# A change to a kernel

A Trainium2 kernel in raw Bass. Each change is traced through the code before it is run; then its result is given, and at the end why.

## The inputs

From the reference program:

~~~python
D_MODEL = 2048
BATCH = 1
SEQ = 256
DEPTH = 1
N_META = 16
BLOCK = 128
PAD = BLOCK - N_META
EPS = 1e-6
NEG = -1e30
FOX_HEADS = 8
FOX_HEAD_DIM = D_MODEL // 16
FOX_WIDTH = FOX_HEADS * FOX_HEAD_DIM
CONV_CH = D_MODEL // 2
CONV_K = 3
GLA_HEADS = 4
GLA_DK = D_MODEL // 16
GLA_DV = D_MODEL // 8
GLA_RANK = 16
GLA_TAU = 16.0
D_FF = D_MODEL * 11 // 4
MLP_CONV_K = 3
SPLIT_SIZES = (FOX_WIDTH, FOX_WIDTH, FOX_WIDTH, FOX_HEADS,
               CONV_CH, CONV_CH, CONV_CH,
               GLA_HEADS * GLA_DK, GLA_HEADS * GLA_DK, GLA_HEADS * GLA_DV, GLA_HEADS * GLA_DV, GLA_RANK,
               D_MODEL, D_MODEL, D_MODEL)
N_IN = sum(SPLIT_SIZES)
SPLIT_POINTS = tuple(sum(SPLIT_SIZES[:i + 1]) for i in range(len(SPLIT_SIZES) - 1))
FOX_F_START = 3 * FOX_WIDTH
kernel_name = 'hybrid_fox_shortconv_gla_block'
_drawn_inputs = setup_inputs
def setup_inputs(seed: int = 0) -> dict:
    key = jax.random.key(seed)
    ks = jax.random.split(key, 20)
    def nrm(k, shape, scale):
        return jax.random.normal(k, shape, jnp.float32) * scale
    w_in = nrm(ks[3], (DEPTH, D_MODEL, N_IN), D_MODEL ** -0.5)
    w_in = w_in.at[:, :, FOX_F_START:FOX_F_START + FOX_HEADS].multiply(0.1)
    return {
        'x': nrm(ks[0], (BATCH, SEQ, D_MODEL), 1.0),
        'meta_tokens': nrm(ks[1], (N_META, D_MODEL), 1.0),
        'norm1_g': 1.0 + nrm(ks[2], (DEPTH, D_MODEL), 0.1),
        'w_in': w_in,
        'fox_b_f': 3.0 + nrm(ks[4], (DEPTH, FOX_HEADS), 0.1),
        'gate_b': nrm(ks[5], (DEPTH, 3 * D_MODEL), 0.01),
        'conv_w': nrm(ks[6], (DEPTH, CONV_K, CONV_CH), CONV_K ** -0.5),
        'gla_w_g2': nrm(ks[7], (DEPTH, GLA_RANK, GLA_HEADS * GLA_DK), GLA_RANK ** -0.5),
        'gla_b_g': nrm(ks[8], (DEPTH, GLA_HEADS * GLA_DK), 0.1),
        'gla_norm_g': 1.0 + nrm(ks[9], (DEPTH, GLA_HEADS * GLA_DV), 0.1),
        'w_a_o': nrm(ks[10], (DEPTH, FOX_WIDTH, D_MODEL), FOX_WIDTH ** -0.5),
        'w_b_o': nrm(ks[11], (DEPTH, CONV_CH, D_MODEL), CONV_CH ** -0.5),
        'w_c_o': nrm(ks[12], (DEPTH, GLA_HEADS * GLA_DV, D_MODEL), (GLA_HEADS * GLA_DV) ** -0.5),
        'w_o': nrm(ks[13], (DEPTH, D_MODEL, D_MODEL), D_MODEL ** -0.5),
        'norm2_g': 1.0 + nrm(ks[14], (DEPTH, D_MODEL), 0.1),
        'w_up': nrm(ks[15], (DEPTH, D_MODEL, 2 * D_FF), D_MODEL ** -0.5),
        'mlp_conv_w': nrm(ks[16], (DEPTH, MLP_CONV_K, 2 * D_FF), MLP_CONV_K ** -0.5),
        'w_down': nrm(ks[17], (DEPTH, D_FF, D_MODEL), D_FF ** -0.5),
        'final_norm_g': 1.0 + nrm(ks[18], (D_MODEL,), 0.1),
    }
def setup_inputs(seed=0):
    import zlib
    import numpy as np
    out = dict(_drawn_inputs(seed))
    spreads = {}
    factors = {'fox_b_f': 50.656, 'gate_b': 24.155, 'gla_b_g': 4.522}
    for name, (base, spread) in spreads.items():
        noise = np.random.default_rng([zlib.crc32(name.encode()), seed]).standard_normal(out[name].shape)
        drawn = base * np.exp(spread * noise) if base else spread * noise
        out[name] = __import__('jax').numpy.asarray(drawn.astype(out[name].dtype))
    for name, factor in factors.items():
        out[name] = (out[name] * factor).astype(out[name].dtype)
    return out
~~~

## The kernel

This version passes the check below. Parts that the changes do not touch are left out, as marked.

~~~python
from contextlib import ExitStack
import concourse.bass as bass
from concourse import mybir
ALU = mybir.AluOpType
ACT = mybir.ActivationFunctionType
F32 = mybir.dt.float32
F32R = mybir.dt.float32r
AX_X = mybir.AxisListType.X
P = 128
EPS = 1e-6
NEG = -1e30
SLOTS = 4
# ... lines 13 to 41 left out
def hybrid_layer(nc, x, meta_tokens, norm1_g, w_in, fox_b_f, gate_b, conv_w, gla_w_g2, gla_b_g,
                 gla_norm_g, w_a_o, w_b_o, w_c_o, w_o, norm2_g, w_up, mlp_conv_w, w_down,
                 final_norm_g, out):
    _, SEQ, D = x.shape
    META = meta_tokens.shape[0]
    T = META + SEQ
# ... lines 48 to 52 left out
    GH = GK // P
    GV = w_c_o.shape[1]
# ... lines 55 to 70 left out
    DV = GV // GH
    assert META == 4 * SB and SEQ == 2 * P and FW == CH == GV == 8 * P and DV == 2 * P and CONV_K == 3
# ... lines 73 to 91 left out
    BLK = 32
    VTOK_DMAS = (P // BLK) * (1 + P // BLK)
    GV_DMAS = VTOK_DMAS
    PT_DMAS = (P // BLK) * (2 + P // BLK)
    DK = KJ * COLS // DCOLS
    DQ = FT // DK
    BR_SET, BR_PER = (0, 0), (4, 4)
# ... lines 99 to 101 left out
    GT_SET = tuple(BR_SET[s] + BR.trips * BR_PER[s] for s in range(2))
# ... lines 103 to 105 left out
    with ExitStack() as ctx:
        def sem(name):
            return ctx.enter_context(nc.semaphore(name))
# ... lines 109 to 111 left out
        ps = ctx.enter_context(nc.psum_tensor("ps", [P, 8, 512], F32))
        AUX = [ps[:, 4 + b, :] for b in range(4)]
# ... lines 114 to 169 left out
        blockd = sb("blockd", [P, T], F32, brt)
        every = sb("every", [P, P + SB], F32, brt)
        lmask = sb("lmask", [P, NA + NB], F32, brt)
        fv = sb("fv", [P, 2, T], F32, brt)
# ... lines 174 to 177 left out
        gvm = spare[:, 5 * P:5 * P + 3 * BLK].rearrange("p (g x) -> p g x", x=BLK)
# ... lines 179 to 182 left out
        fvm = sb("fvm", [P, 2, BLK], F32, brt)
# ... lines 184 to 186 left out
        sch = sb("sch", [BLK, 2, BLK], F32, brt)
# ... lines 188 to 192 left out
        eb = sb("eb", [P, T], F32, gates)
# ... lines 194 to 200 left out
        gvt = gvk[:, 0:4, :].rearrange("p g v -> p (g v)").rearrange("p (c v) -> p c v", c=2)
        gvt0 = gvk0[:, 0:2, :].rearrange("p g v -> p (g v)")
        kdtok, kdtok0 = gvk[:, 4, :], gvk0[:, 2, :]
        state = sb("state", [P, 2, DV], F32, brt)
        cc, ch = fv[:, :, 0:NC], fk[:, :, 0:NC]
        gr = gv[:, :, 0:NQ]
        fvb = gv[:].rearrange("p h t -> p (h t)")[:, 0:2 * SEQ].rearrange("p (h t) -> p h t", h=2)
# ... lines 208 to 216 left out
        att = sc[:, 0, 0:T]
        ptm = sb("ptm", [P, 2, 2, BLK], F32, late)
# ... lines 219 to 243 left out
        H2T_DMAS = 2 * (P // BLK) ** 2
# ... lines 245 to 253 left out
        set_free = [sem("set0_free"), sem("set1_free")]
        vec = sem("vec")
        x_in = [sem(f"x_in{c}") for c in range(4)]
        xa_in, xa_ps, xa_copied, wg2_in = sem("xa_in"), sem("xa_ps"), sem("xa_copied"), sem("wg2_in")
        g1_in, g1_ps, g1_ok = sem("g1_in"), sem("g1_ps"), sem("g1_ok")
        narrow_in, narrow_ok = sem("narrow_in"), sem("narrow_ok")
        par_in = sem("par_in")
        small_in = sem("small_in")
        sp_turn = sem("sp_turn")
        const_set, mask_step = sem("const_set"), sem("mask_step")
        narrow_zero = sem("narrow_zero")
        par_t, par_ok = sem("par_t"), sem("par_ok")
        xt_ps, xt_copied, xt_odd_copied, x_squared = sem("xt_ps"), sem("xt_copied"), sem("xt_odd_copied"), sem("x_squared")
        warm_set, pads_zero = sem("warm_set"), sem("pads_zero")
        msum_ps, stat_inv, stat_root, diag_ready, rs1_ps, rs1_ready = (
            sem(n) for n in ("msum_ps", "stat_inv", "stat_root", "diag_ready", "rs1_ps", "rs1_ready"))
        sel_ready = sem("sel_ready")
        xg_hi, xg_lo = sem("xg_hi"), sem("xg_lo")
        narrow_ps, nrw_ready, f_abs = sem("narrow_ps"), sem("nrw_ready"), sem("f_abs")
        z_ps, z_abs, z_min, z_exp, z_log, f_log = (sem(n) for n in ("z_ps", "z_abs", "z_min", "z_exp", "z_log", "f_log"))
        gate_ready = sem("gate_ready")
        b_ready = sem("b_ready")
        c_ready, ctok_ps, ctok_copied = sem("c_ready"), sem("ctok_ps"), sem("ctok_copied")
        bh_ready, eb_ready = sem("bh_ready"), sem("eb_ready")
        tri_sub, off_sub, tri_exp, off_exp = sem("tri_sub"), sem("off_sub"), sem("tri_exp"), sem("off_exp")
# ... lines 279 to 285 stand in the diff
        crow_out, crep_in, cmask_step, cmask_ready, fvb_ready, vtok_in, score_ps = sem("crow_out"), sem("crep_in"), sem("cmask_step"), sem("cmask_ready"), sem("fvb_ready"), sem("vtok_in"), sem("score_ps")
        smax_ready, p_exp, p_ready, ptb_ready, pt_in, pv_ps = (sem(n) for n in ("smax_ready", "p_exp", "p_ready", "ptb_ready", "pt_in", "pv_ps"))
        r_silu, oc_full, oc_hi, oa_hi, oa_lo, ob_full, ob_hi, bo_lo = (sem(n) for n in ("r_silu", "oc_full", "oc_hi", "oa_hi", "oa_lo", "ob_full", "ob_hi", "bo_lo"))
        mix_full, mix_hi, mix_lo = sem("mix_full"), sem("mix_hi"), sem("mix_lo")
        h2_hi, h2_lo, h2_squared, h2sq_sum = (sem(n) for n in ("h2_hi", "h2_lo", "h2_squared", "h2sq_sum"))
        r2_ps, r2_step, r2_inv, r2_root = sem("r2_ps"), sem("r2_step"), sem("r2_inv"), sem("r2_root")
        gate_conv, gate_silu, act_full, act_hi, act_lo = (sem(n) for n in ("gate_conv", "gate_silu", "act_full", "act_hi_ok", "act_lo_ok"))
        gf_in, h2b_ready, h2t_in, y_squared, y_gained = (sem(n) for n in ("gf_in", "h2b_ready", "h2t_in", "y_squared", "y_gained"))
        fst_inv, fst_root, fst_ready, y_scaled, y_scaled_act, y_out = (
            sem(n) for n in ("fst_inv", "fst_root", "fst_ready", "y_scaled", "y_scaled_act", "y_out"))
        last_ps, last_sum, last_squared, most_ps, most_sum = (sem(n) for n in ("last_ps", "last_sum", "last_squared", "most_ps", "most_sum"))
        def panel(buf, s):
            return buf[:, s, :].rearrange("p (j n) -> p j n", j=KJ)
        def wide(buf, s):
            return buf[:, s, :].rearrange("p (j n) -> p j n", n=DCOLS)
        def part(ph, i, q, buf):
            at = DPAD + ph.slot(q) * KJ * COLS - (DAT if ph is DN and i * DN.n + q >= SLOTS else 0)
            return buf[:, at:at + KJ * COLS]
        def streamed(i, q, buf):
            return part(DN, i, q, buf).rearrange("p (j n) -> p j n", n=DCOLS)
        def store(eng, g, b):
            eng.dma_start(out[0, b * P:(b + 1) * P, g * DCOLS:(g + 1) * DCOLS], ybuf[:, g, b, :]).then_inc(y_out, 16)
        def tiles(buf, s, j, n):
# ... lines 309 to 324 left out
        def _(sp):
# ... lines 326 to 378 left out
            for i in range(DN.trips):
                for q in range(DN.n):
# ... lines 381 to 387 left out
                    if i == 0 and q == SLOTS:
                        sp.wait_ge(set_free[1], DN_SET[1])
# ... lines 390 to 395 left out
        def _(pool):
# ... lines 397 to 407 left out
            masks = [(blocks(blockd[:, 0:META], 1, SB), META // SB, SB, SB),
                     (blocks(blockd[:, META:T], 2, SB), P // SB, SB, SB)]
# ... lines 410 to 446 left out
            pool.wait_ge(ctok_copied, 1)
            for i in range(BR.trips):
# ... lines 449 to 457 left out
                for vb in range(P // BLK):
                    own = slice(vb * BLK, (vb + 1) * BLK)
                    nc.gpsimd.dma_start(gvk0[0:META, :, own], gvm[vb * BLK:vb * BLK + META, :, :]).then_inc(gvt_in, 16)
                    for tb in range(P // BLK):
                        rows = slice(tb * BLK, (tb + 1) * BLK)
                        nc.gpsimd.dma_start(gvk[rows, :, own], gvb[own, :, rows]).then_inc(gvt_in, 16)
                pool.wait_ge(fvb_ready, i + 1)
                if i > 0:
                    pool.wait_ge(pv_ps, i)
                for fb in range(P // BLK):
                    own = slice(fb * BLK, (fb + 1) * BLK)
                    nc.gpsimd.dma_start(vtok0[0:META, :, own], fvm[fb * BLK:fb * BLK + META, :, :]).then_inc(vtok_in, 16)
                    for tb in range(P // BLK):
                        nc.gpsimd.dma_start(vtok[tb * BLK:(tb + 1) * BLK, :, own],
                                            fvb[own].rearrange("p h (c t) -> p (h c) t", c=2)[:, :, tb * BLK:(tb + 1) * BLK]
                                            ).then_inc(vtok_in, 16)
                pool.wait_ge(crep_in, 32 * (i + 1))
                pool.wait_ge(st1_ready, i + 1)
                parts = ((P, 0, T, ctok[:, 1, :]), (P, T, META + P, ctok[:, 0, :]), (QM, T + META + P, META, ctok0[:]))
                for h in range(2):
                    for rows, at, keys, own in parts:
                        ins = nc.gpsimd.tensor_scalar(cmask[0:rows, h, at:at + keys], crep[0:rows, h, 0:keys], -1.0,
                                                      own[0:rows, 2 * i + h:2 * i + h + 1], ALU.mult, ALU.add)
# ... lines 481 to 490 left out
                for qb in range(P // BLK):
                    rows, at = slice(qb * BLK, (qb + 1) * BLK), QM + qb * BLK
                    for c in range(2):
                        nc.gpsimd.dma_start(pt0[0:META, :, at + c * P:at + c * P + BLK],
                                            ptm[qb * BLK:qb * BLK + META, :, c, :]).then_inc(pt_in, 16)
                    for kb in range(P // BLK):
                        keys = slice(kb * BLK, (kb + 1) * BLK)
                        nc.gpsimd.dma_start(six[0][keys, :, rows], six[1][rows, :, keys]).then_inc(pt_in, 16)
            for g in range(NG):
                pool.wait_ge(h2b_ready, 4 * g + 4)
                for b in range(2):
                    for fb in range(P // BLK):
                        for tb in range(P // BLK):
                            at = b * P + tb * BLK
                            rows = ybuf[tb * BLK:(tb + 1) * BLK, g, b, :].rearrange("p (n f) -> p n f", f=P)
                            nc.gpsimd.dma_start(rows[:, :, fb * BLK:(fb + 1) * BLK],
                                                h2b[fb * BLK:(fb + 1) * BLK, :, at:at + BLK]).then_inc(h2t_in, 16)
# ... lines 508 to 513 left out
        def _(act):
# ... lines 515 to 577 left out
                    act.wait_ge(z_abs, 1)
                    nc.scalar.activation(lall[:], lall[:], ACT.Exp, scale=-1.0).then_inc(z_exp, 1)
                if q == 9:
                    act.wait_ge(z_exp, 1)
                    nc.scalar.activation(flog[:], flog[:], ACT.Ln, bias=ones[0:FH, 0:1]).then_inc(f_log, 1)
                    nc.scalar.activation(lall[:], lall[:], ACT.Ln, bias=ones[:, 0:1]).then_inc(z_log, 1)
            def mixers(i, q):
                if q == 0:
                    act.wait_ge(b_ready, i + 1)
                    nc.scalar.activation(bh[:], ball[:, bass.ds(i, 1), :].rearrange("p a t -> p (a t)"),
                                         ACT.Copy, scale=1.0 / 16).then_inc(bh_ready, 1)
                    act.wait_ge(bh_ready, i + 1)
                    nc.scalar.activation(eb[:], bh[:], ACT.Exp).then_inc(eb_ready, 1)
                if q == 3:
                    act.wait_ge(tri_sub, i + 1)
                    nc.scalar.activation(tri[:], tri[:], ACT.Exp).then_inc(tri_exp, 1)
                if q == 4:
                    act.wait_ge(off_sub, i + 1)
                    nc.scalar.activation(qk[:, :, META:T], qk[:, :, META:T], ACT.Abs)
                    nc.scalar.activation(qk[:, LV - 2:LV, 0:META], qk[:, LV - 2:LV, 0:META], ACT.Abs).then_inc(off_abs, 1)
                    nc.scalar.activation(kd[:], kd[:], ACT.Exp, scale=-1.0)
                    act.wait_ge(off_abs, i + 1)
# ... lines 600 to 608 stand in the diff
                        ins = nc.scalar.activation(on[:, e, :], AUX[1 + 2 * e][:, Q0:T], ACT.Copy,
                                                   scale=par[:, bass.ds(i * 2 + (GN + e), 1)])
                    ins.then_inc(go_copied, 1)
                if q == 21:
                    act.wait_ge(gstat_inv, i + 1)
                    nc.scalar.activation(rstd[:, 0:NQ], rinv[:, 0:NQ], ACT.Sqrt).then_inc(gstat_root, 1)
                if i == 0 and q == 5:
                    act.wait_ge(ctok_ps, 1)
                    nc.scalar.copy(ctok[:].rearrange("p b h -> p (b h)"), AUX[3][:, 0:2 * FH])
                    nc.scalar.copy(ctok0[:], AUX[3][0:QM, 2 * FH:3 * FH]).then_inc(ctok_copied, 1)
                if q in (22, 23):
                    h = q - 22
                    act.wait_ge(smax_ready, i * 2 + (h + 1))
                    for part, rows, t in attention_parts(h):
                        ins = nc.scalar.activation(part, part, ACT.Exp,
                                                   bias=nmax[0:rows, h, t:t + 1], accum_out=psum_row[0:rows, h, t:t + 1])
                    ins.then_inc(p_exp, 1)
                if q == 25:
                    act.wait_ge(set_free[1], i * BR_PER[1] + (BR_SET[1] + 4))
                    nc.scalar.activation(sil[:], gr, ACT.Silu).then_inc(r_silu, 1)
                if q == 28:
                    act.wait_ge(oc_full, i + 1)
# ... lines 631 to 649 left out
            def gate_trip(i, first):
                for q in range(GT.n):
# ... lines 652 to 656 left out
                    if q in (3, 7, 11):
                        g = q // 4
                        act.wait_ge(set_free[g % 2], i * 3 + (GT_SET[g % 2] + (1 + g // 2)))
# ... lines 660 to 669 left out
            with act.Fori(0, WO.trips) as i:
                for q in range(WO.n):
                    round_panel(WO, i, q + LOOK)
                    if q % 4 == 3:
                        pair = q // 4
                        act.wait_ge(set_free[pair], i + (WO_SET[pair] + 1))
# ... lines 676 to 696 left out
            def down_trip(i):
                for q in range(DN.n):
# ... lines 699 to 703 left out
                    if q % DQ == DQ - 1 and g < NG - 1:
                        for b in range(2):
                            act.wait_ge(set_free[g % 2], DN_SET[g % 2] + 2 * (g // 2) + b + 1)
# ... lines 707 to 736 left out
        def _(dve):
            chain = [0, 0, 0]
            def link(ins):
                chain[2] += 1
                ins.then_inc(vec, 1)
# ... lines 742 to 759 left out
            def root_step(i, n):
                link(nc.vector.tensor_tensor(newt[:, 0:n], rstd[:, 0:n], rstd[:, 0:n], ALU.mult))
                linked(i)
                link(nc.vector.scalar_tensor_tensor(out=newt[:, 0:n], in0=newt[:, 0:n], scalar=-0.5, in1=var[:, 0:n],
                                                    op0=ALU.mult, op1=ALU.mult))
                linked(i)
                link(nc.vector.scalar_tensor_tensor(out=rstd[:, 0:n], in0=newt[:, 0:n], scalar=1.5, in1=rstd[:, 0:n],
                                                    op0=ALU.add, op1=ALU.mult))
                linked(i)
            def evacuate(dst, ph, i, q, st, n, a=0):
# ... lines 770 to 772 left out
                nc.vector.tensor_tensor(dst, acc, r, ALU.mult).then_inc(set_free[st], 1)
# ... lines 774 to 777 left out
            nc.vector.tensor_reduce(fsel[:], ident[:].rearrange("p (j r) -> p r j", r=NWC)[:, 0:FH, :], AX_X, ALU.add).then_inc(sel_ready, 1)
            nc.vector.tensor_reduce(msel[:], ident[:].rearrange("p (c m) -> p m c", m=META), AX_X, ALU.add).then_inc(sel_ready, 1)
# ... lines 780 to 782 left out
            link(nc.vector.memset(every[:], 0.0))
            linked(0)
            link(nc.vector.memset(subs(every[:])[:, :, 0:1], 1.0))
# ... lines 786 to 796 left out
            for c in range(4):
# ... lines 798 to 803 left out
                if c == 1:
                    dve.wait_ge(msum_ps, 1)
                    link(nc.vector.tensor_copy(sst[0:META, 3, 2:3], ps[0:META, 3, 0:1]))
            def first_branch(q):
                if q == 2:
                    linked(0)
                    dve.wait_ge(x_squared, 3)
                    link(nc.vector.tensor_scalar(sst[:, 0, 0:2], ssq[:, 0:2], 1.0 / D, EPS, ALU.mult, ALU.add))
                    link(nc.vector.tensor_scalar(sst[:, 0, 2:3], sst[:, 3, 2:3], 1.0 / D, EPS, ALU.mult, ALU.add))
                    linked(0)
                    nc.vector.reciprocal(sst[:, 1, :], sst[:, 0, :]).then_inc(stat_inv, 1)
                if q == 3:
                    dve.wait_ge(stat_root, 1)
                    link(nc.vector.tensor_tensor(sst[:, 4, :], sst[:, 2, :], sst[:, 2, :], ALU.mult))
                    linked(0)
                    link(nc.vector.scalar_tensor_tensor(out=sst[:, 4, :], in0=sst[:, 4, :], scalar=-0.5, in1=sst[:, 0, :],
                                                        op0=ALU.mult, op1=ALU.mult))
                    linked(0)
                    link(nc.vector.scalar_tensor_tensor(out=sst[:, 2, :], in0=sst[:, 4, :], scalar=1.5, in1=sst[:, 2, :],
                                                        op0=ALU.add, op1=ALU.mult))
# ... lines 824 to 835 left out
                if q == 6:
                    dve.wait_ge(z_ps, 2)
                    dve.wait_ge(small_in, 16)
                    for n in range(2):
                        nc.vector.tensor_scalar(fmin[:, n * FS:(n + 1) * FS], ZB[n][0:FH, T:T + FS], bf[:, 0:1], 0.0, ALU.add, ALU.min)
                    for g in range(GH):
                        dve.wait_ge(z_ps, g + 1)
                        ins = nc.vector.tensor_scalar(zall[:, g, :], ZB[g][:, 0:T], par[:, BG + g:BG + g + 1], 0.0, ALU.add, ALU.min)
                    ins.then_inc(z_min, 1)
                if q == 10:
                    dve.wait_ge(z_min, 1)
                    dve.wait_ge(f_log, 1)
                    nc.vector.tensor_tensor_scan(crow, fmin[:], flog[:], 0.0, ALU.add, ALU.subtract).then_inc(c_ready, 1)
                    dve.wait_ge(z_log, 1)
                    for g in range(GH):
                        for a, b in ((0, META), (META, META + P), (META + P, T)):
                            ins = nc.vector.tensor_tensor_scan(ball[:, g, a:b], zall[:, g, a:b], lall[:, g, a:b], 0.0, ALU.add, ALU.subtract)
# ... lines 853 to 857 left out
            def mixers(i, q):
# ... lines 859 to 877 left out
                if q == 5:
                    dve.wait_ge(set_free[0], i * BR_PER[0] + (BR_SET[0] + 2))
                    dve.wait_ge(off_exp, i + 1)
                    nc.vector.tensor_tensor(kd[:], kd[:], gqk[:, 1, 0:META + P], ALU.mult).then_inc(kd_ready, 1)
                    for n, level in enumerate(LEVELS):
                        a = 0 if 2 * level <= META else META
                        first, second = halves(qk[:, n, a:T], level)
                        nc.vector.tensor_tensor(first, first, halves(gqk[:, 1, a:T], level)[0], ALU.mult)
                        ins = nc.vector.tensor_tensor(second, second, halves(gqk[:, 0, a:T], level)[1], ALU.mult)
                    ins.then_inc(off_ready, 1)
                    dve.wait_ge(eb_ready, i + 1)
                    nc.vector.tensor_tensor(qe[:], gqk[:, 0, :], eb[:], ALU.mult).then_inc(qe_ready, 1)
                if q in (6, 7, 8):
                    if q == 6:
                        dve.wait_ge(tri_exp, i + 1)
                    for r in ((0,), (1,), (2, 3))[q - 6]:
                        ins = nc.vector.tensor_tensor(tri_r(r), tri_r(r), k16[:, :, r:r + 1].broadcast_to([P, NSB, SB - r]), ALU.mult)
                    if q == 8:
                        link(ins)
                if q in (9, 10, 11):
                    if q == 9:
                        linked(0)
                    for r in ((0,), (1,), (2, 3))[q - 9]:
# ... lines 901 to 912 stand in the diff
                            own = lprod[:, LEVEL_AT[n]:LEVEL_AT[n] + P].rearrange("p (c i t) -> p c i t", c=2, t=level)
                            link(nc.vector.tensor_tensor(second, second, own, ALU.add))
# ... lines 915 to 937 stand in the diff
                    dve.wait_ge(gstat_ps, i + 1)
                    link(nc.vector.tensor_scalar(var[:, 0:NQ], AUX[0][:, 0:NQ], 1.0 / DV, EPS, ALU.mult, ALU.add))
                    linked(0)
                    nc.vector.reciprocal(rinv[:, 0:NQ], var[:, 0:NQ]).then_inc(gstat_inv, 1)
                if q == 23:
                    dve.wait_ge(gstat_root, i + 1)
                    root_step(0, NQ)
                    dve.wait_ge(go_copied, i + 1)
                    link(nc.vector.tensor_tensor(on, on, rstd[:, 0:NQ].unsqueeze(1).broadcast_to([P, 2, NQ]), ALU.mult))
                if q in (21, 22):
                    h = q - 21
                    S = AUX[1 + 2 * h]
                    dve.wait_ge(score_ps, i * 2 + (h + 1))
                    dve.wait_ge(cmask_ready, i + 1)
                    nc.vector.tensor_tensor(sc[:, h, 0:T + META + P], S[:, 0:T + META + P], cmask[:, h, 0:T + META + P], ALU.add)
                    link(nc.vector.tensor_tensor(sch[0:QM, h, 0:META], S[0:QM, T + META + P:432],
                                                 cmask[0:QM, h, T + META + P:432], ALU.add))
                    linked(0)
                    for part, rows, t in attention_parts(h):
                        ins = nc.vector.tensor_reduce(nmax[0:rows, h, t:t + 1], part, AX_X, ALU.max, negate=True)
                    ins.then_inc(smax_ready, 1)
                if q == 24:
                    for h in range(2):
                        dve.wait_ge(p_exp, i * 2 + (h + 1))
                        link(nc.vector.reciprocal(pinv[:, h, :], psum_row[:, h, :]))
# ... lines 963 to 967 left out
                if q == 24:
                    dve.wait_ge(p_ready, i * 2 + 2)
                    for h in range(2):
                        nc.vector.transpose(out=ptb[:, h, 0:P], in_=sc[:, h, T + META:T + META + P])
                        nc.vector.transpose(out=ptb[:, h, P:3 * P], in_=sc[:, h, META:T])
                        nc.vector.transpose(out=ptm[:, h, 0, :], in_=sc[:, h, T:T + BLK])
                        nc.vector.transpose(out=ptm[:, h, 1, :], in_=sc[:, h, 0:BLK])
                        ins = nc.vector.transpose(out=pt0[0:BLK, h, 0:BLK], in_=sch[:, h, :])
# ... lines 976 to 990 left out
                if q == 3:
                    pair_done(BR, i, q + SCQ)
                    nc.vector.tensor_tensor(gqk[:, 1, :], ps[:, 1, 0:T], rs1[:], ALU.mult)
                    nc.vector.scalar_tensor_tensor(out=gqk[:, 0, Q0:T], in0=ps[:, 0, Q0:T], scalar=float(P) ** -0.5, in1=rs1[:, Q0:T],
                                                   op0=ALU.mult, op1=ALU.mult).then_inc(set_free[0], 1)
                if q == 19:
                    pair_done(BR, i, q + SCQ)
                    nc.vector.scalar_tensor_tensor(out=fq[:, :, Q0:T], in0=pset(0, NC)[:, :, QW:], scalar=float(P) ** -0.5,
                                                   in1=rs1[:, Q0:T].unsqueeze(1).broadcast_to([P, 2, NQ]),
                                                   op0=ALU.mult, op1=ALU.mult).then_inc(set_free[0], 1)
                if q in (7, 11, 15, 23):
                    if q == 15:
                        dve.wait_ge(gvt_in, (i + 1) * GV_DMAS * 16)
                    if q == 23:
                        dve.wait_ge(vtok_in, (i + 1) * VTOK_DMAS * 16)
                    dst, a, n = {7: (gv[:], 0, T), 11: (fv[:], 0, T), 15: (fk[:], 0, T), 23: (gr, Q0, NQ)}[q]
                    evacuate(dst, BR, i, q + SCQ, (q // 4) % 2, n, a)
                if q == 7:
                    dve.wait_ge(set_free[1], i * BR_PER[1] + (BR_SET[1] + 2))
                    dve.wait_ge(kd_ready, i + 1)
                    for e in range(2):
                        for c in range(2):
                            nc.vector.transpose(out=gvb[:, 2 * c + e, :], in_=gv[:, e, META + c * P:META + (c + 1) * P])
                        nc.vector.transpose(out=gvm[:, e, :], in_=gv[:, e, 0:BLK])
                    nc.vector.transpose(out=gvb[:, 4, :], in_=kd[:, META:META + P])
                    nc.vector.transpose(out=gvm[:, 2, :], in_=kd[:, 0:BLK]).then_inc(gvb_ready, 1)
            def conv_branch(i, q):
# ... lines 1018 to 1021 left out
                if q == 8:
                    dve.wait_ge(set_free[1], i * BR_PER[1] + (BR_SET[1] + 1))
                    dve.wait_ge(set_free[0], i * BR_PER[0] + (BR_SET[0] + 1))
                    link(nc.vector.tensor_tensor(cc, cc, ch, ALU.mult))
                if q == 9:
                    linked(0)
                    for k in range(CONV_K):
                        for n in range(2):
# ... lines 1030 to 1032 left out
                            else:
                                ins = nc.vector.scalar_tensor_tensor(out=cy[:, n, :], in0=cc[:, n, k:k + NQ], scalar=tap,
                                                                     in1=cy[:, n, :], op0=ALU.mult, op1=ALU.add)
                        link(ins)
                        linked(0)
                if q == 10:
                    link(nc.vector.tensor_tensor(cy, cy, rs1[:, Q0:T].unsqueeze(1).broadcast_to([P, 2, NQ]), ALU.mult))
# ... lines 1040 to 1059 left out
            def gate_trip(i, first):
                if not first:
                    trip(1)
                for q in range(GT.n):
# ... lines 1064 to 1069 left out
                    if q == 13:
                        dve.wait_ge(gate_ready, i * 3 + 1)
                        pair_done(GT, i, q)
                        nc.vector.tensor_tensor(mixf[:], pset(1, NC)[:, :, QW:], gate[:, 0], ALU.mult).then_inc(set_free[1], 1)
                    if q == 15:
                        dve.wait_ge(gate_ready, i * 3 + 2)
                        dve.wait_ge(set_free[1], i * 3 + (GT_SET[1] + 2))
                        pair_done(GT, i, q)
                        nc.vector.tensor_tensor(mixt[:], pset(0, NC)[:, :, QW:], gate[:, 1], ALU.mult).then_inc(set_free[0], 1)
                        dve.wait_ge(gate_ready, i * 3 + 3)
                        dve.wait_ge(set_free[0], i * 3 + (GT_SET[0] + 3))
                        link(nc.vector.tensor_tensor(mixf[:], mixf[:], mixt[:], ALU.add))
                        linked(0 if first else i)
                    if q == 17:
# ... lines 1084 to 1087 left out
                        nc.vector.tensor_tensor(mixt[:], pset(1, NC)[:, :, QW:], gate[:, 2], ALU.mult).then_inc(set_free[1], 1)
                        dve.wait_ge(set_free[1], i * 3 + (GT_SET[1] + 3))
                        nc.vector.tensor_tensor(mixf[:], mixf[:], mixt[:], ALU.add).then_inc(mix_full, 1)
# ... lines 1091 to 1098 left out
            link(nc.vector.memset(sqsum[:], 0.0))
            linked(0)
            straight_done()
            with dve.Fori(0, WO.trips) as i:
                for q in range(WO.n):
                    split_panel(WO, i, q + LOOK)
                    if q % 4 == 3:
# ... lines 1106 to 1108 left out
                        nc.vector.tensor_tensor(hT[:, at, Q0:T], hT[:, at, Q0:T], pset(pair, NC)[:, :, QW:], ALU.add).then_inc(set_free[pair], 1)
                        dve.wait_ge(h2_squared, i * 2 + (pair + 1))
                        for n in range(2):
                            nc.vector.tensor_tensor(sqsum[:, 0:NQ], sqsum[:, 0:NQ], osqm[:, n, :], ALU.add).then_inc(h2sq_sum, 1)
# ... lines 1113 to 1120 left out
            def up_trip(i, first, group=None):
                trip(5)
                for q in range(UP.n):
                    if group is not None and q < 4:
                        if group == 0:
                            dve.wait_ge(set_free[0], UP_SET[0])
                            dve.wait_ge(set_free[1], UP_SET[1])
# ... lines 1128 to 1131 left out
                    if first and q == 1:
                        dve.wait_ge(r2_ps, 1)
                        nc.vector.tensor_scalar(var[:, 0:NQ], AUX[0][:, 0:NQ], 1.0 / D, EPS, ALU.mult, ALU.add).then_inc(r2_step, 1)
                        dve.wait_ge(r2_step, 1)
                        nc.vector.reciprocal(rinv[:, 0:NQ], var[:, 0:NQ]).then_inc(r2_inv, 1)
                    if first and q == 2:
# ... lines 1138 to 1143 left out
                        nc.vector.scalar_tensor_tensor(out=rstd[:, 0:NQ], in0=newt[:, 0:NQ], scalar=1.5, in1=rstd[:, 0:NQ],
                                                       op0=ALU.add, op1=ALU.mult).then_inc(r2_step, 1)
                        dve.wait_ge(r2_step, 4)
                    if q % 4 == 3:
# ... lines 1148 to 1150 left out
                        nc.vector.tensor_tensor(uu[:], pset(half, NC)[:, :, QW:], rstd[:, 0:NQ].unsqueeze(1).broadcast_to([P, 2, NQ]),
                                                ALU.mult).then_inc(set_free[half], 1)
                        dve.wait_ge(set_free[half], i + (UP_SET[half] + 1))
                        for k in range(CONV_K):
                            for n in range(2):
# ... lines 1156 to 1158 left out
                                else:
                                    ins = nc.vector.scalar_tensor_tensor(out=y[:, n, :], in0=uu[:, n, k:k + SEQ], scalar=tap,
                                                                         in1=y[:, n, :], op0=ALU.mult, op1=ALU.add)
                            if k == CONV_K - 1 and not half:
                                ins.then_inc(gate_conv, 1)
                            else:
                                link(ins)
# ... lines 1166 to 1178 left out
            def down_trip(i):
                for q in range(DN.n):
                    if not (i == DN.trips - 1 and q + LOOK >= DN.n):
                        split_panel(DN, i, q + LOOK)
                    if q % DQ == DQ - 1:
# ... lines 1184 to 1188 left out
                        for b in range(2):
                            nc.vector.tensor_tensor(ybuf[:, g, b, :], ybuf[:, g, b, :], ps[:, 2 * (g % 2) + b, :],
                                                    ALU.add).then_inc(set_free[g % 2], 1)
            for i in range(DN.trips):
                down_trip(i)
            def add_last(b, part):
# ... lines 1195 to 1198 left out
                nc.vector.tensor_tensor(own, own, acc, ALU.add).then_inc(last_sum, 1)
            def add_most():
                dve.wait_ge(most_ps, 1)
                own = ybuf[:, NG - 1, 1, :]
                nc.vector.tensor_tensor(own, own, ps[:, 2 * ((NG - 1) % 2) + 1, :], ALU.add).then_inc(most_sum, 1)
                dve.wait_ge(most_sum, 1)
            def mean_last(b, part, into):
                dve.wait_ge(last_squared, b + part + 1)
                link(nc.vector.scalar_tensor_tensor(out=into, in0=ysq[:, b, NG - 1 + part:NG + part], scalar=-4.0 / D,
                                                    in1=ysum[:, 1, b:b + 1], op0=ALU.mult, op1=ALU.add))
# ... lines 1209 to 1212 left out
            def refine_last(b):
                root = tokst[:, 2, b:b + 1]
                dve.wait_ge(fst_root, b + 1)
                link(nc.vector.scalar_tensor_tensor(out=tokst[:, 3, b:b + 1], in0=root, scalar=tokst[:, 0, b:b + 1],
                                                    in1=root, op0=ALU.mult, op1=ALU.mult))
                linked(0)
                nc.vector.scalar_tensor_tensor(out=root, in0=tokst[:, 3, b:b + 1], scalar=3.0, in1=root,
                                               op0=ALU.add, op1=ALU.mult).then_inc(fst_ready, 1)
# ... lines 1221 to 1228 left out
            link(nc.vector.tensor_reduce(ysum[:, 0, :], ysq[:, :, 0:NG - 1], AX_X, ALU.add))
            linked(0)
            link(nc.vector.tensor_scalar(ysum[:, 1, :], ysum[:, 0, :], -4.0 / D, -4.0 * EPS, ALU.mult, ALU.add))
# ... lines 1232 to 1249 left out
        def _(pe):
# ... lines 1251 to 1297 left out
            def first_branch(q):
# ... lines 1299 to 1306 left out
                    nc.tensor.transpose(AUX[0][:, 0:NPAR], prow[0:NPAR, 0, :], ident[0:NPAR, 0:NPAR])
                    nc.tensor.transpose(AUX[0][:, NPAR:NPAR + NCV], prow[0:NCV, 1, :], ident[0:NCV, 0:NCV])
                    for k in range(CONV_K):
                        at = NPAR + NCV + k * 2 * FT
                        ins = nc.tensor.transpose(AUX[0][:, at:at + 2 * FT], prow[0:2 * FT, 2 + k, :], ident[0:2 * FT, 0:2 * FT])
                    ins.then_inc(par_t, 1)
                if q == 5:
                    pe.wait_ge(diag_ready, 1)
                    nc.tensor.matmul(AUX[3][:, 0:T], ones[:], diag[:], start=True, stop=True).then_inc(rs1_ps, 1)
                if q == 5:
                    pe.wait_ge(narrow_ok, 1)
                    for k in range(KT // 4):
                        for j in range(4):
                            ins = nc.tensor.matmul(AUX[1][NWC * j:NWC * (j + 1), 0:T], nws[:, 4 * j + k, :], hT[:, 4 * j + k, :],
                                                   start=k == 0, stop=k == KT // 4 - 1, tile_position=(0, NWC * j))
                    ins.then_inc(narrow_ps, 1)
                if q == 6:
                    pe.wait_ge(nrw_ready, 1)
                    pe.wait_ge(wg2_in, 64)
                    pe.wait_ge(rs1_ready, 1)
                    pe.wait_ge(set_free[0], 1)
                    for n in range(2):
                        nc.tensor.matmul(ZB[n][0:FH, T:T + FS], fsel[:], nrw[:, n * FS:(n + 1) * FS], start=True, stop=True)
# ... lines 1330 to 1336 stand in the diff
                        for c in range(2):
                            tok = slice(META + c * P, META + (c + 1) * P)
                            if level == 32:
                                moving, w = qk[:, n, tok], P
                            else:
                                moving, w = halves(qk[:, n, tok], level)[1], P // 2
                            nc.tensor.matmul(out_[:, at + c * w:at + (c + 1) * w], qk[:, n, tok], moving, start=True, stop=True)
                    for n in range(2):
                        at = META_AT - NA + n * META
# ... lines 1346 to 1362 stand in the diff
                pe.wait_ge(qe_ready, i + 1)
                for e in range(2):
                    o = AUX[1 + 2 * e]
                    cols = slice(e * P, (e + 1) * P)
                    ins = nc.tensor.matmul(o[:, 0:META], gvt0[:, cols], att[:, 0:META], start=True, stop=True)
                    for c in range(2):
                        tok = slice(META + c * P, META + (c + 1) * P)
                        nc.tensor.matmul(o[:, tok], gvt[:, c, cols], att[:, tok], start=True, stop=False)
                        ins = nc.tensor.matmul(o[:, tok], state[:, c, cols], qe[:, tok], start=False, stop=True)
                ins.then_inc(go_ps, 1)
            def fox_scores(i):
                pe.wait_ge(set_free[0], i * BR_PER[0] + (BR_SET[0] + 4))
                pe.wait_ge(set_free[1], i * BR_PER[1] + (BR_SET[1] + 3))
                pe.wait_ge(go_copied, i + 1)
                for h in range(2):
                    S = AUX[1 + 2 * h]
                    nc.tensor.matmul(S[:, 0:T], fq[:, h, META + P:T], fk[:, h, 0:T], start=True, stop=True)
                    nc.tensor.matmul(S[:, T:T + META + P], fq[:, h, META:META + P], fk[:, h, 0:META + P], start=True, stop=True)
                    nc.tensor.matmul(S[0:QM, T + META + P:432], fq[:, h, Q0:META], fk[:, h, 0:META], start=True,
                                     stop=True).then_inc(score_ps, 1)
            def fox_rows():
                pe.wait_ge(c_ready, 1)
                pe.wait_ge(z_abs, 1)
                pe.wait_ge(z_min, 1)
                for c in range(2):
                    nc.tensor.transpose(AUX[3][:, c * FH:(c + 1) * FH], crow[:, META + c * P:META + (c + 1) * P], ident[0:FH, 0:FH])
                nc.tensor.transpose(AUX[3][0:QM, 2 * FH:3 * FH], crow[:, Q0:META], ident[0:FH, 0:FH]).then_inc(ctok_ps, 1)
            def fox_output(i):
                pe.wait_ge(pt_in, (i + 1) * PT_DMAS * 16)
                pe.wait_ge(vtok_in, (i + 1) * VTOK_DMAS * 16)
                for h in range(2):
                    o = AUX[1 + 2 * h]
                    nc.tensor.matmul(o[:, Q0:T], vtok0[:, h, :], pt0[:, h, :], start=True, stop=False)
                    nc.tensor.matmul(o[:, META:T], vtok[:, 2 * h, :], pt[:, h, 0:2 * P], start=False, stop=False)
                    ins = nc.tensor.matmul(o[:, META + P:T], vtok[:, 2 * h + 1, :], pt[:, h, 2 * P:3 * P], start=False, stop=True)
# ... lines 1398 to 1404 stand in the diff
                    nc.tensor.matmul(AUX[0][:, 0:NQ], ones[:], osq[:, 0, :], start=True, stop=True).then_inc(gstat_ps, 1)
                    fox_scores(i)
                if q == 34:
                    fox_output(i)
                if i == 0 and q == 4:
                    fox_rows()
            window = [(C0, NC)] * 3 + [(0, T)] * 4 + [(C0, NC)] * 2
            for i in range(BR.trips):
                for q in range(BR.n):
                    pair = q // 4
                    st = (0, 1, 2, 0, 1, 0, 1, 0, 1)[pair]
                    before = (0, 0, 0, 1, 1, 2, 2, 3, 3)[pair]
                    if q % 4 == 0 and pair != 2 and i + before > 0:
                        pe.wait_ge(set_free[st], i * BR_PER[st] + (BR_SET[st] + before))
                    if i == 0 and pair == 0:
                        pe.wait_ge(xg_lo, 2 * (q + 1))
                    if i == 0 and q == 8:
                        pe.wait_ge(par_ok, 1)
                    if i == 0 and q == 12:
                        pe.wait_ge(z_abs, 1)
                        pe.wait_ge(z_min, 1)
                    if i > 0 and q == 8:
# ... lines 1427 to 1436 left out
            def gate_trip(i, first):
                for q in range(GT.n):
# ... lines 1439 to 1448 left out
                    if kq == 0:
                        pe.wait_ge(set_free[st], i * 3 + (GT_SET[st] + before))
# ... lines 1451 to 1459 left out
            with pe.Fori(0, WO.trips) as i:
                for q in range(WO.n):
                    st, kq = q // 4, q % 4
                    if kq == 0:
                        pe.wait_ge(set_free[st], i + WO_SET[st])
# ... lines 1465 to 1467 left out
            def up_trip(i, first):
                for q in range(UP.n):
                    st, kq = q // 4, q % 4
                    if kq == 0:
                        pe.wait_ge(set_free[st], i + UP_SET[st])
# ... lines 1473 to 1502 left out
            def down_trip(i):
                for q in range(DN.n - SLOTS if i == DN.trips - 1 else DN.n):
                    g, kq = 2 * i + q // DQ, q % DQ
                    st = g % 2
                    if kq == 0:
                        pe.wait_ge(set_free[st], DN_SET[st] + 2 * (g // 2))
# ... lines 1509 to 1542 left out
~~~

## The check

Each version is built for the chip and then run in the instruction-level simulator with its race detector on. The run must end, and the outputs must be finite and agree with the reference within bounds. A version can fail by a data race, a semaphore race, a deadlock, NaN or inf, wrong values, a read of memory that it has not written, or a refusal by the build. The simulator fills memory that was never written with NaN and refuses most reads of bytes that still belong to an earlier tile.

## Change 1, to the kernel above

~~~diff
--- before.py
+++ after.py
@@ -279,7 +279,7 @@
         off_abs, off_masked = sem("off_abs"), sem("off_masked")
         kd_ready, off_ready, tri_ready, qe_ready = sem("kd_ready"), sem("off_ready"), sem("tri_ready"), sem("qe_ready")
         gvb_ready, gvt_in = sem("gvb_ready"), sem("gvt_in")
-        off_ps, tri_ps, st0_ps, st1_ps = sem("off_ps"), sem("tri_ps"), sem("st0_ps"), sem("st1_ps")
+        off_ps, tri_ps, st1_ps = sem("off_ps"), sem("tri_ps"), sem("st1_ps")
         st0_ready, st1_ready, att_ready, go_ps, go_copied = (sem(n) for n in ("st0_ready", "st1_ready", "att_ready", "go_ps", "go_copied"))
         gsq_sum = sem("gsq_sum")
         gstat_ps, gstat_inv, gstat_root = sem("gstat_ps"), sem("gstat_inv"), sem("gstat_root")
@@ -600,9 +600,9 @@
                     nc.scalar.activation(qk[:, :, META:T], qk[:, :, META:T], ACT.Exp, scale=-1.0)
                     nc.scalar.activation(qk[:, LV - 2:LV, 0:META], qk[:, LV - 2:LV, 0:META], ACT.Exp, scale=-1.0).then_inc(off_exp, 1)
                 if q == 15:
-                    act.wait_ge(st0_ps, i + 1)
+                    act.wait_ge(st1_ps, i + 1)
                     nc.scalar.copy(state[:, 0, :], AUX[3][:, 0:DV]).then_inc(st0_ready, 1)
-                if q == 17:
+                if q == 18:
                     act.wait_ge(go_ps, i + 1)
                     nc.scalar.activation(osq[:], ps[:, 5:8:2, Q0:T], ACT.Square)
                     for e in range(2):
@@ -901,12 +901,24 @@
                         ins = nc.vector.tensor_tensor(tri_r(r), tri_r(r), q16[:, :, r:SB], ALU.mult)
                     if q == 11:
                         ins.then_inc(tri_ready, 1)
-                if q == 10:
+                if q == 12:
+                    dve.wait_ge(set_free[0], i * BR_PER[0] + (BR_SET[0] + 3))
+                    for h in range(2):
+                        nc.vector.transpose(out=fvm[:, h, :], in_=fv[:, h, 0:BLK])
+                        ins = nc.vector.transpose(out=fvb[:, h, :], in_=fv[:, h, META:T])
+                    ins.then_inc(fvb_ready, 1)
+                if q == 15:
                     dve.wait_ge(off_ps, i + 1)
                     nc.vector.tensor_tensor(lprod[:, 0:NA], AUX[1][:, 0:NA], lmask[:, 0:NA], ALU.mult)
                     nc.vector.tensor_tensor(lprod[:, NA:NA + NB], AUX[2][:, 0:NB], lmask[:, NA:NA + NB], ALU.mult).then_inc(off_masked, 1)
-                if q == 11:
+                    dve.wait_ge(st0_ready, i + 1)
+                    dve.wait_ge(st1_ps, i + 1)
+                    nc.vector.scalar_tensor_tensor(out=state[:, 1, :], in0=state[:, 0, :], scalar=eb[:, META + P - 1:META + P],
+                                                   in1=AUX[3][:, DV:2 * DV], op0=ALU.mult, op1=ALU.add).then_inc(st1_ready, 1)
+                if q == 16:
                     dve.wait_ge(off_masked, i + 1)
+                    dve.wait_ge(tri_ps, i + 1)
+                    nc.vector.tensor_tensor(att, AUX[0][:, 0:T], blockd[:], ALU.mult)
                     for n, level in enumerate(LEVELS):
                         if level != 32:
                             second = lprod[:, 0:2 * P].rearrange("p (c i t) -> p c i t", c=2, t=2 * level)[:, :, :, level:]
@@ -915,23 +927,10 @@
                             linked(0)
                     link(nc.vector.tensor_tensor(lprod[:, META_AT:META_AT + META], lprod[:, META_AT:META_AT + META],
                                                  lprod[:, META_AT + META:META_AT + 2 * META], ALU.add))
-                if q == 12:
-                    dve.wait_ge(set_free[0], i * BR_PER[0] + (BR_SET[0] + 3))
-                    for h in range(2):
-                        nc.vector.transpose(out=fvm[:, h, :], in_=fv[:, h, 0:BLK])
-                        ins = nc.vector.transpose(out=fvb[:, h, :], in_=fv[:, h, META:T])
-                    ins.then_inc(fvb_ready, 1)
-                if q == 15:
-                    dve.wait_ge(tri_ps, i + 1)
-                    link(nc.vector.tensor_tensor(att, AUX[0][:, 0:T], blockd[:], ALU.mult))
                     linked(0)
                     nc.vector.tensor_tensor(att[:, 0:META], att[:, 0:META], lprod[:, META_AT:META_AT + META], ALU.add)
                     nc.vector.tensor_tensor(att[:, META:T], att[:, META:T], lprod[:, 0:2 * P], ALU.add).then_inc(att_ready, 1)
-                    dve.wait_ge(st0_ready, i + 1)
-                    dve.wait_ge(st1_ps, i + 1)
-                    nc.vector.scalar_tensor_tensor(out=state[:, 1, :], in0=state[:, 0, :], scalar=eb[:, META + P - 1:META + P],
-                                                   in1=AUX[2][:, 0:DV], op0=ALU.mult, op1=ALU.add).then_inc(st1_ready, 1)
-                if q == 18:
+                if q == 19:
                     dve.wait_ge(go_copied, i + 1)
                     nc.vector.tensor_tensor(osq[:, 0, :], osq[:, 0, :], osq[:, 1, :], ALU.add).then_inc(gsq_sum, 1)
                 if q == 21:
@@ -1330,7 +1329,10 @@
                     for g in range(GH):
                         nc.tensor.matmul(ZB[g][:, 0:T], wg2[:, g * P:(g + 1) * P], nrw[:], start=True, stop=True).then_inc(z_ps, 1)
             def gla_state_parts(i, q):
-                if q == 9:
+                if q == 14:
+                    pe.wait_ge(ctok_copied, 1)
+                    pe.wait_ge(gvt_in, (i + 1) * GV_DMAS * 16)
+                    pe.wait_ge(tri_ready, i + 1)
                     pe.wait_ge(off_ready, i + 1)
                     for n, level in enumerate(LEVELS):
                         out_, at = (AUX[1], LEVEL_AT[n]) if LEVEL_AT[n] < NA else (AUX[2], LEVEL_AT[n] - NA)
@@ -1346,17 +1348,12 @@
                         ins = nc.tensor.matmul(AUX[2][:, at:at + META], qk[:, LV - 2 + n, 0:P], qk[:, LV - 2 + n, 0:META],
                                                start=True, stop=True)
                     ins.then_inc(off_ps, 1)
-                if q == 14:
-                    pe.wait_ge(ctok_copied, 1)
-                    pe.wait_ge(off_masked, i + 1)
-                    pe.wait_ge(gvt_in, (i + 1) * GV_DMAS * 16)
-                    nc.tensor.matmul(AUX[3][:, 0:DV], kdtok0, gvt0, start=True, stop=True).then_inc(st0_ps, 1)
-                    pe.wait_ge(tri_ready, i + 1)
+                    nc.tensor.matmul(AUX[3][:, 0:DV], kdtok0, gvt0, start=True, stop=True)
+                    nc.tensor.matmul(AUX[3][:, DV:2 * DV], kdtok, gvt[:, 0, :], start=True, stop=True).then_inc(st1_ps, 1)
                     for r in range(SB):
                         ins = nc.tensor.matmul(subs(AUX[0][:, 0:T])[:, :, r:SB], every[:, SB - r:SB - r + P], tri_r(r),
                                                start=(r == 0), stop=(r == SB - 1))
                     ins.then_inc(tri_ps, 1)
-                    nc.tensor.matmul(AUX[2][:, 0:DV], kdtok, gvt[:, 0, :], start=True, stop=True).then_inc(st1_ps, 1)
             def gla_output(i):
                 pe.wait_ge(st1_ready, i + 1)
                 pe.wait_ge(att_ready, i + 1)
@@ -1398,7 +1395,7 @@
                 ins.then_inc(pv_ps, 1)
             def mixers(i, q):
                 gla_state_parts(i, q)
-                if q == 16:
+                if q == 17:
                     gla_output(i)
                 if q == 20:
                     pe.wait_ge(gsq_sum, i + 1)
~~~

### Trace

1. The hunks in diff order.
 - Semaphores: `st0_ps` is dropped.
 - ACT: the state copy at q 15 now waits `st1_ps`. The `go_ps` block moves from q 17 to q 18.
 - DVE: the `fvb` transposes stay at q 12 but move up in the text. `lprod` masking moves from q 10 to q 15, followed there by the `state[:, 1, :]` update, which now reads `AUX[3][:, DV:2 * DV]`. The level sums and the `att` product and adds come together at q 16, and the `att` product loses its `link`. The `osq` sum moves from q 18 to q 19.
 - PE: the off matmuls move from q 9 to q 14, the `off_masked` wait goes, the second state matmul goes to bank 7 columns 256:512 ahead of the tri matmuls, and `gla_output` moves from q 16 to q 17.

2. Dropped name. `st0_ps` had one increment and one wait in the diff, and both are replaced. The new wait is `act.wait_ge(st1_ps, i + 1)`, against one increment per trip. Trip 0 reaches 1, and trip i reaches i+1. DVE waits for the same value, and nothing decrements it.

3. Bank 7 geometry. DV = 256, so `AUX[3][:, 0:DV]` and `AUX[3][:, DV:2 * DV]` fill 512 fp32 columns, which is 2048 bytes, exactly one bank. Does the second `start=True` harm the first result? The Trainium skill's PSUM page states that `first_mm` clears bits over the whole bank and leaves data alone. The first matmul is already `stop=True` and nothing accumulates later, so its data stays.

4. Collisions in bank 7. ACT reads it after `st1_ps`, which sits on the second matmul. PE matmuls complete in program order, so both writes are done. PE then writes bank 4 (tri), not bank 7. DVE reads columns 256:512 only after `dve.wait_ge(st0_ready, i + 1)`, so the ACT and DVE reads do not overlap. The next PE write to bank 7 is `gla_output`, behind `pe.wait_ge(st1_ready, i + 1)`.

5. First write of bank 7 in a trip. The removed `off_masked` wait came from DVE q 10. Was it the only thing ordering earlier DVE readers of that bank? The off matmuls now sit behind `pe.wait_ge(tri_ready, i + 1)`, incremented at DVE q 11, a later point in the same DVE stream. Everything that `off_masked` covered there is therefore still covered. `ctok_copied` still covers ACT's trip 0 read.

6. Banks 5 and 6. The off matmuls wait `off_ready` as before and start later. In the old code the second state matmul, behind `off_masked`, reused bank 6. That reuse is gone, so the removed wait has no remaining job there. DVE reads the two banks after `off_ps`, while PE is on banks 7 and 4. `gla_output` rewrites bank 5 after `att_ready`, which comes after the `lprod` masking on DVE.

7. The `qk` bytes now live from q 5 until PE q 14. Among printed writers, ACT's Abs and Exp of trip i precede `off_ready`. The next trip's DVE and ACT writers follow DVE q 15, which waited `off_ps`. Printed lines show nothing between that rewrites `qk`, but its allocation is left out.

8. The unlinked product `nc.vector.tensor_tensor(att, AUX[0][:, 0:T], blockd[:], ALU.mult)`. Is its result safe for `att[:, 0:META] + lprod`? Between them are several level additions, each with `link` and `linked(0)`, then the META addition with `link` and `linked(0)`. The VectorE queue is strict FIFO and the next operation starts after the pipe empties. A wait on a later instruction's completion therefore covers the product too, and the read is several operations away.

9. Chain count. One `link` fewer per trip. `link` does `chain[2] += 1` as the stream is emitted, and the mixers use `linked(0)`, which suggests that the count follows what was emitted. The body of `linked` is left out. The number of `vec` increments and the recorded count move together through `link`.

10. `lprod`: masked at q 15 with `off_masked` on the second product; q 16 waits `off_masked` before adding. The second product completes after the first, so both halves are ready. The final adds follow the META sum's `linked(0)`.

11. Deadlock hunt, trip i. PE q 14 needs `ctok_copied` (ACT q 5), `gvt_in` (Pool after DVE q 7), `tri_ready` (DVE q 11) and `off_ready` (DVE q 5). None needs DVE q 15. DVE q 15 then needs `off_ps`, `st1_ps` (both PE q 14) and `st0_ready` (ACT q 15, needing `st1_ps`). DVE q 16 needs `tri_ps` (PE q 14). PE q 17 needs `att_ready` and `st1_ready`; ACT q 18 needs `go_ps`; DVE q 19 needs `go_copied`; PE q 20 needs `gsq_sum`. Each arrow points backward, in first, middle and last trips alike. The weight-panel evacuations keep their places: `fk` at DVE q 15 follows the new block, and `fq` at q 19 the osq sum.

12. Readers of `st1_ready`. Formerly it followed the tri matmuls and all `att` work. Now `st1_ps` is ahead of the tri matmuls, and `st1_ready` ahead of the level sums. PE also waits `att_ready`. Pool waits only `pool.wait_ge(st1_ready, i + 1)` before writing `cmask`. Does `cmask` share bytes with `tri` or `lprod`? If it does, Pool could write while PE reads `tri` or DVE adds `lprod`, which would be a data race. The allocations of `cmask`, `tri` and `lprod` are left out. `fvb_ready` of this trip already follows the previous trip's `cmask` reads, so the wait hints at some sharing, but `eb` or `qk`, whose trip reads (all of `qk`'s; `eb`'s last in the printed state update) end by `st1_ready`, would explain it as well. The printed lines cannot settle this.

13. `att` is `sc[:, 0, 0:T]`. It is written after `tri_ps`, read by PE at q 17, and `sc` is next written at q 21 after `score_ps`, which follows `go_copied`. That order holds.

14. Operand rules. The state update has one SBUF tensor, one PSUM tensor and a `[P, 1]` scalar, so one PSUM tensor input. The matmuls write fp32 within one bank each.

15. Weighing. No certain fault appears in the printed lines. The riskiest new access is the DVE read of bank 7 beside ACT's read, closed by `dve.wait_ge(st0_ready, i + 1)`. The remaining doubt is the earlier `st1_ready` that releases Pool's `cmask` writes, possible only through an unseen overlay. The forecast is that the version should pass, with a data race as the main alternative.

Verdict before the run: it passes the check (chance of passing: 63 in 100).

### Result

The version passed the check. It also gave the right result on a Trainium2 chip.

## Why change 1 passed

A near version failed with a data race:

~~~text
PsumBankConflict: PSUM bank conflict (core 0): Activation READ(ps) and the earlier PE WRITE(ps) both use PSUM bank 7, partitions 0-31, and nothing orders them: the earlier instruction is PE instruction #750 and engine Activation is only synchronized with PE instructions through #749.
Prior Instruction I-5997 :  PE Matmult out=[dt.float32@ps_set+3840:[[4096, 128], [1, 256]]] in=[dt.float32@gvk_set:[[640, 128], [1, 256]], dt.float32@gvk_set+512:[[640, 128], [1, 128]]] start_tensor_calc=True stop_tensor_calc=True tile_size=(128, 128) tile_position=(0, 0)  update:S[st1_ps]++1
[cut]
~~~

From that version to this one:

~~~diff
--- before.py
+++ after.py
@@ -280,5 +280,5 @@
         kd_ready, off_ready, tri_ready, qe_ready = sem("kd_ready"), sem("off_ready"), sem("tri_ready"), sem("qe_ready")
         gvb_ready, gvt_in = sem("gvb_ready"), sem("gvt_in")
-        off_ps, tri_ps, st0_ps, st1_ps = sem("off_ps"), sem("tri_ps"), sem("st0_ps"), sem("st1_ps")
+        off_ps, tri_ps, st1_ps = sem("off_ps"), sem("tri_ps"), sem("st1_ps")
         st0_ready, st1_ready, att_ready, go_ps, go_copied = (sem(n) for n in ("st0_ready", "st1_ready", "att_ready", "go_ps", "go_copied"))
         gsq_sum = sem("gsq_sum")
@@ -601,5 +601,5 @@
                     nc.scalar.activation(qk[:, LV - 2:LV, 0:META], qk[:, LV - 2:LV, 0:META], ACT.Exp, scale=-1.0).then_inc(off_exp, 1)
                 if q == 15:
-                    act.wait_ge(st0_ps, i + 1)
+                    act.wait_ge(st1_ps, i + 1)
                     nc.scalar.copy(state[:, 0, :], AUX[3][:, 0:DV]).then_inc(st0_ready, 1)
                 if q == 18:
@@ -1349,5 +1349,5 @@
                                                start=True, stop=True)
                     ins.then_inc(off_ps, 1)
-                    nc.tensor.matmul(AUX[3][:, 0:DV], kdtok0, gvt0, start=True, stop=True).then_inc(st0_ps, 1)
+                    nc.tensor.matmul(AUX[3][:, 0:DV], kdtok0, gvt0, start=True, stop=True)
                     nc.tensor.matmul(AUX[3][:, DV:2 * DV], kdtok, gvt[:, 0, :], start=True, stop=True).then_inc(st1_ps, 1)
                     for r in range(SB):
~~~

The place most easily broken is bank 7. `AUX[3][:, 0:DV]` and `AUX[3][:, DV:2 * DV]` are columns 0:256 and 256:512 of one 2 KiB bank, and PE writes them with two adjacent matmuls while ACT must read the first half. Disjoint columns do not help. The Trainium skill's PSUM page says a TensorE write and a ScalarE read collide by bank × 32-partition quadrant; the message applies the same rule ("both use PSUM bank 7, partitions 0-31").

The near version put `.then_inc(st0_ps, 1)` on the first matmul and had ACT wait on that. Its message names the second matmul, at ps+3840 = 7·512 + 256, as PE #750, with Activation synchronized only through #749. The Activation side is cut off, but the only Activation wait that the repair changes is the one before `nc.scalar.copy(state[:, 0, :], AUX[3][:, 0:DV])`, so that copy is the reader.

Here `act.wait_ge(st1_ps, i + 1)` waits for the second matmul. By the same page matmuls complete in program order, so both writes are done. DVE's read then follows `dve.wait_ge(st0_ready, i + 1)`, and the next printed PE write to the bank, in `gla_output`, follows `pe.wait_ge(st1_ready, i + 1)`. The near version on a chip: not run.

The trace in hindsight. Step 4 decided it: "ACT reads it after `st1_ps`" and "both writes are done" close the near version's pair, although step 15 names the DVE/ACT reads as riskiest.

Step 8, "the next operation starts after the pipe empties", is false as stated: the VectorE page adds that an op that is not held starts earlier. The `link`/`linked(0)` pairs carry the order instead.

Step 12, "Pool waits only", is false: `pool.wait_ge(crep_in, 32 * (i + 1))`, `fvb_ready` and, for i > 0, `pv_ps` come earlier on Pool.

Steps 7 and 12 rested on left-out allocations, step 9 on `linked`'s left-out body and a guess. The pass settles the `cmask` overlay and chain-count doubts for the simulator; the chip run gave the right result.

To carry over. When two matmul results are packed into one PSUM bank and quadrant, check that the first engine to read either half is behind a wait that proves the last of these matmuls complete, such as one on its semaphore or on that of a later matmul, since the conflict goes by bank and quadrant, not by columns.
